# A change to a kernel

A Trainium2 kernel in Tile. Each change is traced through the code before it is run; then its result is given, and at the end why.

## The inputs

From the reference program:

~~~python
D_MODEL = 1024
BATCH = 1
SEQ = 512
DEPTH = 1
CHUNK = 64
HEAD_DIM = 64
D_A = 384
HEADS_A = D_A // HEAD_DIM
D_B = 256
HEADS_B = D_B // HEAD_DIM
D_C = 384
HEADS_C = D_C // HEAD_DIM
D_MIX = D_A + D_B + D_C
IN_COLS = 2 * D_A + 3 * D_B + 2 * D_C
CONV_A_WIDTH = 31
CONV_B_WIDTH = 3
SG_BLOCK = 128
PEER_HEADS = 8
D_KEY = 256
N_KEYS = 128
N_EXPERTS = N_KEYS * N_KEYS
TOPK = 16
PEER_BLOCK = 128
PLE_DIM = 256
EPS = 1e-6
DEPTH_2 = 2
N_MIXERS = 2
N_GLA = (DEPTH_2 + 1) // 2
N_MLA = DEPTH_2 // 2
GLA_HEADS = 4
GLA_DK = D_MODEL // 2 // GLA_HEADS
GLA_DV = D_MODEL // GLA_HEADS
GLA_GATE_RANK = 16
GLA_TAU = 16.0
GLA_CHUNK = 64
MLA_HEADS = 8
MLA_NOPE = 128
MLA_ROPE = 64
MLA_VDIM = 128
MLA_Q_RANK = 384
MLA_KV_RANK = 256
ROPE_THETA = 10000.0
Q_BLOCK = 128
D_FF = -(-8 * D_MODEL // (3 * 256)) * 256
_drawn_inputs = setup_inputs
def setup_inputs(seed=0):
    out = dict(first_inputs(seed))
    for name, value in second_inputs(seed + 1).items():
        if name != "x":
            out[name + "_2"] = value
    return out
def setup_inputs(seed=0):
    import zlib
    import numpy as np
    out = dict(_drawn_inputs(seed))
    spreads = {}
    factors = {'conv_a_b': 2.802,
     'ln_a_b': 6.004,
     'ln_c_g': 4.249,
     'ln_c_b': 8.0,
     'g_ffn': 4.868,
     'g_ple': 5.77,
     'norm_mix_2': 2.954,
     'norm_ffn_2': 3.144,
     'gla_g_out_2': 5.14,
     'mla_g_q_2': 8.0,
     'mla_g_kv_2': 8.0,
     'final_norm_2': 2.829}
    for name, (base, spread) in spreads.items():
        noise = np.random.default_rng([zlib.crc32(name.encode()), seed]).standard_normal(out[name].shape)
        drawn = base * np.exp(spread * noise) if base else spread * noise
        out[name] = __import__('jax').numpy.asarray(drawn.astype(out[name].dtype))
    for name, factor in factors.items():
        out[name] = (out[name] * factor).astype(out[name].dtype)
    return out
~~~

## The kernel

This version passes the check below. Parts that the changes do not touch are left out, as marked.

~~~python
from contextlib import ExitStack, contextmanager
import numpy as np
import concourse.bass as bass
import concourse.tile as tile
from concourse import mybir
from concourse.masks import make_identity
F32 = mybir.dt.float32
F32R = mybir.dt.float32r
BF16 = mybir.dt.bfloat16
I32 = mybir.dt.int32
U32 = mybir.dt.uint32
AF = mybir.ActivationFunctionType
ALU = mybir.AluOpType
AX = mybir.AxisListType
PSUM = bass.MemoryType.PSUM
DRAM = bass.MemoryType.DRAM
P = 128
S = 512
NT = S // P
# ... lines 20 to 25 stand in the diff
TOPK = 16
ROWS = [16 // (i + 1) for i in range(16)]
NCAND = sum(ROWS)
E2 = 128
GE = 4
# ... lines 31 to 35 left out
GH = 4
GCH = 64
LEVELS = (32, 16, 8, 4, 2, 1)
FULL = slice(0, S)
HALVES = (slice(0, S // 2), slice(S // 2, S))
HS = S // 2
EARLY = 4
MH = 8
# ... lines 44 to 50 stand in the diff
]
COFF = {}
_o = 0
for _n, _w in COLS:
    COFF[_n] = (_o, _w)
# ... lines 56 to 70 stand in the diff
        o = (u % self.ub) * P
# ... lines 72 to 78 stand in the diff
        self.gen = self.make(self.hs, sl)
        next(self.gen)
    def step(self):
        next(self.gen, None)
    def ready(self):
        if not self.hs:
            self.start(HALVES[0])
            self.step()
            self.step()
            self.start(HALVES[1])
        return self
def run(gen):
    for _ in gen:
        pass
def weave(gens, fill=(), every=1):
    gens, fill, n = list(gens), list(fill), 0
    while gens or fill:
        gens = [g for g in gens if next(g, g) is not g]
        n += 1
        if fill and (n % every == 0 or not gens):
            fill.pop(0)()
class Net:
    def __init__(self, ctx, tc, A):
        self.ctx, self.tc, self.nc, self.A = ctx, tc, tc.nc, A
# ... lines 103 to 109 left out
        self.np = pool("np", 1)
        self.mp = pool("mp", 4)
        self.pp = pool("pp", 1, space=PSUM)
        self.dp = pool("dp", 1, space=DRAM)
        self.ident = self.cp.tile([P, P], F32, tag="ident", name="ident")
# ... lines 115 to 124 left out
    def col(self, name, i, n=1):
        o = COFF[name][0] + i
        return self.cols[:, o : o + n]
    def g(self, dt=F32, name="g"):
        return self.gp.tile([P, S], dt, tag="g", name=self.nm(name))
    @contextmanager
    def phase(self, name):
        with self.tc.tile_pool(name=name, bufs=1) as pool:
            before, self.xp = self.xp, pool
            yield pool
            self.xp = before
    def e(self, tag, bufs, dt=F32):
        return self.xp.tile([P, S], dt, tag=tag, name=self.nm(tag), bufs=bufs)
    def small(self, w, dt=F32, tag="sm", bufs=4):
        return self.mp.tile([P, w], dt, tag=f"{tag}{w}", name=self.nm(tag), bufs=bufs)
    def ps(self, tag="mm", bufs=4):
# ... lines 141 to 151 stand in the diff
            c = slice(o, min(o + chunk, w))
            nc.scalar.copy(h[:, c], raw[:, c])
            nc.gpsimd.tensor_tensor(lo[:, c], raw[:, c], h[:, c].bitcast(F32), ALU.subtract)
        return h, lo
    def split(self, src, tag=None, bufs=1, tags=None):
        nc = self.nc
        if tags is not None:
            h, lo = (self.e(t, b, F32R) for t, b in tags)
        else:
            new = (lambda n: self.g(F32R, n)) if tag is None else (lambda n: self.e(tag + n, bufs, F32R))
            h, lo = new("h"), new("l")
        nc.scalar.copy(h, src)
        nc.vector.tensor_tensor(lo, src, h.bitcast(F32), ALU.subtract)
        return h, lo
    def mm3(self, out, w, x, start, stop):
        nc = self.nc
        nc.tensor.matmul(out, w[0], x[0], start=start, stop=False)
        nc.tensor.matmul(out, w[0], x[1], start=False, stop=False)
        nc.tensor.matmul(out, w[1], x[0], start=False, stop=stop)
    def proj(self, st, u0, xs, sl=FULL):
        out = self.ps()[:, : sl.stop - sl.start]
# ... lines 173 to 184 stand in the diff
            for n in range(KD):
                add(n, self.proj(st, u0 + n * len(xs), xs, sl), sl)
                if then is not None and sl.start and n in (1, 4):
                    then.step()
            if done is not None:
# ... lines 190 to 213 stand in the diff
                    nc.vector.tensor_tensor(acc, acc, q, ALU.add)
            out.append((acc, q))
        return out
    def sums(self, sq, ss=None):
        n = len(sq) * HS // P
        ss = self.psm()[:, :n] if ss is None else ss
        for t in range(n):
            acc, q = sq[t * P // HS]
            c = slice(t * P % HS, t * P % HS + P)
            self.nc.tensor.matmul(ss[:, t : t + 1], acc[:, c], self.ones, start=True, stop=False)
            self.nc.tensor.matmul(ss[:, t : t + 1], q[:, c], self.ones, start=False, stop=True)
# ... lines 225 to 242 stand in the diff
        rb = self.psm()[:, :w]
        for t in range(w // P):
            self.nc.tensor.transpose(
# ... lines 246 to 260 stand in the diff
        yield
        r = self.rsqrt(self.sums(sq), dim, (sl.stop - sl.start) // P)
        yield
        then(self.spread(r, sl))
    def normed(self, X, g, rb, hs, sl=FULL, sh=None):
        nc = self.nc
        for k, (h, lo) in enumerate(hs):
            for o in range(sl.start, sl.stop, HS):
# ... lines 269 to 277 left out
                else:
                    nc.scalar.activation(h[:, c], t, AF.Identity, bias=sh(k))
                    nc.vector.scalar_tensor_tensor(lo[:, c], t, sh(k), h[:, c].bitcast(F32), ALU.add, ALU.subtract)
    def scaled_split(self, x, g, tags=None):
        nc = self.nc
        h, lo = (self.g(F32R, n) for n in "hl") if tags is None else (self.e(t, b, F32R) for t, b in tags)
        nc.scalar.activation(h, x, AF.Copy, scale=g)
# ... lines 285 to 296 stand in the diff
        blk = self.col("blk", 0, 2)
        w = 2 * NT
        def stats(tiles):
            ss = self.psm()
            for c, y in enumerate(tiles):
                for t in range(NT):
                    o = c * w + 2 * t
# ... lines 304 to 325 stand in the diff
            out(o)
    def mixers(self, X, then=None):
        def add(n, p, sl):
            self.nc.vector.tensor_tensor(X[n][:, sl], X[n][:, sl], p, ALU.add)
        with self.phase("mx") as mx:
            ys, late, steps = self.mix(X, mx)
            self.proj_out(Stream(self, "w_out"), ys, late, add, then, steps)
# ... lines 333 to 345 stand in the diff
        nc.scalar.copy(rs, self.spread(rc))
        wsT = mx.tile([P, 6, P], F32, tag="wsT", name="wsT")
        nc.sync.dma_start(wsT, self.A["w_sT"])
# ... lines 349 to 364 stand in the diff
        yp = []
# ... lines 366 to 384 stand in the diff
        vp = [self.ps()[:, :384] for _ in range(NT)]
        for k0 in range(0, KD, KD // 2):
            for t in range(NT):
# ... lines 388 to 396 stand in the diff
            nc.vector.tensor_tensor(h6(v), h6(v), m[:, :, None].to_broadcast([P, 6, 64]), ALU.add)
            q = self.g(name="sq")
# ... lines 399 to 416 stand in the diff
            for k in range(1, 3):
# ... lines 418 to 454 stand in the diff
        g = lambda k: self.col("g_ffn", k)
        return Prep(self, lambda hs, sl: self.norm(X, D, lambda rb: self.normed(X, g, rb, hs, sl), sl))
    def peer(self, X, pre=None):
        nc, tc = self.nc, self.tc
        act_d = self.dp.tile([SPILL // GE, P, GE, S], F32, tag="act_d", name="act_d")
        g_d = self.dp.tile([S // GB, P, E2, GB], F32, tag="g_d", name="g_d")
        v3 = lambda a: a.rearrange("p (b t) -> p b t", t=GB)
        with self.phase("pk") as pk:
            a4_ = lambda: pk.tile([P, GE, S], F32, tag="a4", name=self.nm("a4"), bufs=2)
            pre = (pre or self.peer_norm(X)).ready()
# ... lines 465 to 495 left out
            with tc.tile_pool(name="pr", bufs=1) as pr:
# ... lines 497 to 515 left out
    def route(self, pre, pr, fill):
# ... lines 517 to 525 left out
        st = Stream(self, "w_q")
        qs, todo = {}, list(range(EARLY, 2 * HP))
        def evict(n, p, sl):
# ... lines 529 to 550 left out
        def pairs(h, V, I):
# ... lines 552 to 575 left out
            for t in range(NT):
                eq = pr.tile([P, NCAND, TOPK], BF16, tag="eq", name=self.nm("eq"), bufs=2)
                nc.vector.tensor_tensor(eq, i50, cb[:, t, None, :].to_broadcast([P, NCAND, TOPK]), ALU.is_equal)
                ws.append(pr.tile([P, NCAND, TOPK], F32, tag="w", name=self.nm("w"), bufs=NT))
# ... lines 580 to 584 left out
        for h in range(HP):
            V = pr.tile([P, NT, 2, TOPK], F32, tag="V", name=self.nm("V"), bufs=2)
            I = pr.tile([P, NT, 2, TOPK], U32, tag="I", name=self.nm("I"), bufs=2)
# ... lines 588 to 595 left out
        mx = self.small(NT * HP, tag="gm")
# ... lines 597 to 601 left out
        rc = self.small(NT * HP, tag="gr")
# ... lines 603 to 614 left out
        for _ in range(4):
            next(fill, None)
        outs = []
        for src, dt in ((e1f, BF16), (e2f, BF16), (vals.rearrange("p t h k -> p (t h k)"), F32)):
# ... lines 619 to 671 left out
                p = self.ps("gg", 2)
# ... lines 673 to 682 left out
    def ple(self, X, then=None):
        nc = self.nc
        with self.phase("pl"):
# ... lines 686 to 690 left out
            g = lambda k: self.col("g_ple", k)
            half = KD // 2
            xs = [self.scaled_split(X[k], g(k)) for k in range(half)]
            late = [(self.e("x", KD, F32R), self.e("x", KD, F32R)) for k in range(half)]
            st, se = Stream(self, "w_pg"), Stream(self, "w_pe")
            pe, part = [], []
            rs = self.e("rs", 1)
            def scale(rb):
# ... lines 699 to 711 stand in the diff
            def add(n, p, sl):
                if sl == FULL:
                    nc.vector.tensor_tensor(part[n], p, rs, ALU.mult)
                    return
                t = self.e("pg", 4)[:, sl]
                nc.vector.tensor_tensor(t, part[n][:, sl], p, ALU.add)
                nc.scalar.activation(t, t, AF.Sigmoid)
                nc.gpsimd.tensor_tensor(t, t, pe[n][:, sl], ALU.mult)
                late_.append((n, t, sl))
                if len(late_) > 2:
                    last(*late_.pop(0))
# ... lines 723 to 729 stand in the diff
        c = ad.tile([P, D], F32, tag="c", name="c")
        nc.sync.dma_start(c, self.A["c"].to_broadcast([P, D]))
        nc.scalar.activation(c, c, AF.Silu)
        for i in range(96):
            w = ad.tile([P, D], F32, tag="w", name=self.nm("aw"), bufs=2)
            nc.sync.dma_start(w, self.A["ada_w"][i])
            nc.vector.tensor_tensor_reduce(w, w, c, 1.0, 0.0, ALU.mult, ALU.add, self.mod[:, i : i + 1])
        nc.vector.tensor_tensor(self.mod, self.mod, self.col("ada_b", 0, 96), ALU.add)
# ... lines 738 to 755 left out
    def modulate(self, X, i, j):
# ... lines 757 to 759 left out
        return Prep(self, lambda hs, sl: self.norm(X, D, lambda rb: self.normed(X, g, rb, hs, sl, sh), sl))
    def gate_add(self, X, i, j):
        o = 48 * i + 24 * j + 16
        def add(n, p, sl):
            x = X[n][:, sl]
            self.nc.vector.scalar_tensor_tensor(x, p, self.mod[:, o + n : o + n + 1], x, ALU.mult, ALU.add)
# ... lines 766 to 771 stand in the diff
            for k in range(KD):
                q = self.np.tile([P, HS], F32, tag="sq", name=self.nm("sq"), bufs=5)
                nc.scalar.activation(q, X[k][:, sl], AF.Square)
                if k == 0:
                    sq, sg = q, self.np.tile([P, HS], F32, tag="m", name=self.nm("sg"), bufs=3)
                    nc.vector.tensor_scalar(sg, q, self.gf2[:, k : k + 1], None, ALU.mult)
                else:
                    nc.vector.scalar_tensor_tensor(sg, q, self.gf2[:, k : k + 1], sg, ALU.mult, ALU.add)
                    if k < KD - 1:
                        nc.vector.tensor_tensor(sq, sq, q, ALU.add)
            yield
            ss = self.psm()[:, : 2 * n]
            self.sums([(sq, q)], ss[:, :n])
            for t in range(n):
                nc.tensor.matmul(
# ... lines 787 to 804 stand in the diff
            self.proj_out(Stream(self, "gla_w_out"), ys, late, self.gate_add(X, 0, 0), then, steps)
    def gla_mix(self, pre, gl):
        nc = self.nc
        hs = pre.hs
# ... lines 809 to 812 left out
        wl, wlh, wll = self.e("o", 4), self.e("o", 4, F32R), self.e("o", 4, F32R)
# ... lines 814 to 818 left out
        sq, sv, sr = Stream(self, "gla_w_qk"), Stream(self, "gla_w_v"), Stream(self, "gla_w_r")
        qk = [None] * 2 * GH
        b = []
        vt = [[None, None] for _ in range(NT)]
        rs, os_, ys = [None] * 2 * GH, [None] * GH, []
        def evict(n, p, sl=FULL):
# ... lines 825 to 827 left out
        def qk_(n):
            return lambda: evict(n, self.proj(sq, n * KD, hs))
        vp = []
        def v_(n, half):
            def f():
                if half == 0:
                    vp[:] = [self.ps() for _ in range(NT)]
                for t, p in enumerate(vp):
                    sl = slice(t * P, (t + 1) * P)
                    for kk in range(half * KD // 2, (half + 1) * KD // 2):
                        w = sv.unit(n * 32 + 4 * kk, 4)
                        self.mm3(p, (hs[kk][0][:, sl], hs[kk][1][:, sl]), w, kk == 0, kk == KD - 1)
                    if half:
                        vt[t][n] = self.e("v", 8)
                        nc.scalar.copy(vt[t][n], p)
            return f
        def r_(n):
            def f():
                p = self.proj(sr, n * KD, hs)
# ... lines 847 to 860 stand in the diff
            nc.tensor.matmul(z, wg[:16, h * P : (h + 1) * P], glr[:16], start=True, stop=True)
            bg = self.col("gla_b_gate", h)
            b.append(self.e(f"h{h}", 4))
            lm.append(self.e("v", 8))
            nc.scalar.activation(b[h], z, AF.Abs, bias=bg)
            nc.vector.tensor_scalar(lm[h], z, bg, 0.0, ALU.add, ALU.min)
        for a in b:
            nc.scalar.activation(a, a, AF.Exp, scale=-1.0)
        for a in b:
            nc.scalar.activation(a, a, AF.Ln, bias=1.0)
        for a, m in zip(b, lm):
# ... lines 872 to 877 stand in the diff
        def chain(h):
            return self.gla_chain(gl, h, at[h], qk[2 * h + 1], b[h], el[h], vt, os_)
        def gate(h):
            o = os_[h]
            def then(rb):
                for dv in range(2):
                    nc.vector.scalar_tensor_tensor(o[dv], o[dv], self.col("gla_g_out", dv), rb, ALU.mult, ALU.mult)
                    nc.vector.tensor_tensor(o[dv], o[dv], rs[2 * h + dv], ALU.mult)
                    ys.append(self.split(o[dv], tags=((f"h{h}", 4), (f"h{h}", 4))))
            return self.norm(o, 256, then)
        def after(h, nxt):
# ... lines 889 to 895 stand in the diff
        weave([gate(1), chain(2)], [r_(4), r_(5)], 2)
        weave([gate(2), chain(3)], [r_(6), r_(7)], 2)
        late = []
        def rest():
            yield from gate(3)
            late.extend(ys[4:])
        return ys[:4], late, rest()
# ... lines 903 to 946 left out
        nc.scalar.activation(d, d, AF.Exp, scale=1.0 / 16)
# ... lines 948 to 950 left out
        nc.scalar.activation(bh, bh, AF.Exp, scale=1.0 / 16)
# ... lines 952 to 961 left out
        op = [self.ps("gg", 2), self.ps("gg", 2)]
# ... lines 963 to 1032 left out
        nc.scalar.activation(t, ang, AF.Sin, scale=0.5)
# ... lines 1034 to 1045 left out
    def mla(self, X, pre=None, then=None):
        with self.phase("ml") as ml:
            ys = self.mla_mix((pre or self.modulate(X, 1, 0)).ready(), ml)
            self.proj_out(Stream(self, "mla_w_out"), ys[:4], ys[4:], self.gate_add(X, 1, 0), then)
    def mla_mix(self, pre, ml):
        nc = self.nc
        st, sv, su = Stream(self, "mla_w_in"), Stream(self, "mla_w_v"), Stream(self, "mla_w_up", 13)
        lat = {}
        def evict(n, p, sl=FULL):
# ... lines 1055 to 1060 left out
        steps = self.norm(
# ... lines 1062 to 1077 left out
        steps = self.norm(lq, 384, lambda rb: self.normed(lq, lambda k: self.col("mla_g_q", k), rb, cq))
# ... lines 1079 to 1091 left out
        qr, qn, kn, ops, ys = {}, {}, {}, {}, []
# ... lines 1093 to 1101 left out
        def probs(j):
# ... lines 1103 to 1111 left out
            mx, sm, rc = (self.small(1, tag=t) for t in ("mx", "smx", "rcx"))
# ... lines 1113 to 1120 left out
        def turned(j, pe):
            n = j % NT + 1
            tp = self.psm()
            for k in range(n):
                ks = slice(k * P, (k + 1) * P)
                nc.tensor.transpose(tp[:, ks], pe[:, ks], self.ident)
            ph, pl = self.g(F32R, "ph"), self.g(F32R, "pl")
            n *= P
            nc.scalar.copy(ph[:, :n], tp[:, :n])
            nc.vector.tensor_tensor(pl[:, :n], tp[:, :n], ph[:, :n].bitcast(F32), ALU.subtract)
            return ph, pl
        def weighed(j, ph, pl):
            h, i = divmod(j, NT)
            sl = slice(i * P, (i + 1) * P)
            hsl = slice((h % 4) * P, (h % 4 + 1) * P)
            if i == 0:
                ops[h] = self.ps("gg", 2)
            for k in range(i + 1):
                ks = slice(k * P, (k + 1) * P)
                v = vh[k][h // 4]
                self.mm3(ops[h][:, sl], (v[0][:, hsl], v[1][:, hsl]), (ph[:, ks], pl[:, ks]), k == 0, k == i)
            if i == NT - 1:
                ys.append(self.split(ops.pop(h), "y", KD))
        k_nope(0)
        q_rope(0)
# ... lines 1146 to 1152 stand in the diff
                if h < MH:
                    if j % NT == 0 and h % 2 == 0:
                        q_rope(h)
                    elif j % NT == 1:
# ... lines 1157 to 1168 stand in the diff
            self.ffn_(X, i, pre, then)
    def ffn_(self, X, i, pre, then):
        nc = self.nc
        pre = (pre or self.modulate(X, i, 1)).ready()
        si = Stream(self, f"ffn_w_in{i}")
        add = self.gate_add(X, i, 1)
        gs, sg = [None] * FT, {}
        def evict(n, p, sl=FULL):
# ... lines 1177 to 1198 left out
    def output(self, X, out, pre=None):
        pre = (pre or self.ending(X, out)).ready()
        pre.step()
        pre.step()
    def ending(self, X, out):
        nc = self.nc
        def f(hs, sl):
            sq = self.squares(X, sl)
            ts = []
            for k in range(KD):
                ts.append(self.g(name="xg")[:, sl])
                nc.gpsimd.tensor_scalar(ts[k], X[k][:, sl], self.col("final_norm", k), None, ALU.mult)
            yield
            r = self.rsqrt(self.sums(sq), D, HS // P)
            yield
            for q in range(KD // 4):
                for j in range(HS // P):
                    tp = self.ps()
                    for k in range(4):
                        x = ts[4 * q + k][:, j * P : (j + 1) * P]
                        nc.tensor.transpose(tp[:, k * P : (k + 1) * P], x, self.ident)
                    o = self.g(name="o")
                    if j:
                        nc.vector.tensor_scalar(o, tp, r[:, j : j + 1], None, ALU.mult)
                    else:
                        nc.scalar.activation(o, tp, AF.Copy, scale=r[:, j : j + 1])
                    i = sl.start // P + j
                    nc.sync.dma_start(out[i * P : (i + 1) * P, q * S : (q + 1) * S], o)
        return Prep(self, f)
def body(tc, A, out):
    with ExitStack() as ctx:
        net = Net(ctx, tc, A)
        X = net.load_x("xT")
# ... lines 1232 to 1245 left out
def _units(w):
    k, n = w.shape
    return np.ascontiguousarray(w.reshape(k // P, P, n // P, P).transpose(2, 0, 1, 3)).reshape(-1, P, P)
# ... lines 1249 to 1252 left out
def _units_early(w):
    u = _units(w)
    n = EARLY * w.shape[0] // P
    first = u[:n].reshape(EARLY, -1, P, P).swapaxes(0, 1).reshape(n, P, P)
    return np.concatenate([first, u[n:]], 0)
def _units_parts(w):
    h = w.shape[0] // 2
    return np.concatenate([_units(w[:h]), _units(w[h:])], 0)
def _blocks(u, ub=UB):
    n = u.shape[0] // ub
    return np.ascontiguousarray(u.reshape(n, ub, P, P).transpose(0, 2, 1, 3)).reshape(n, P, ub * P)
def _constants():
# ... lines 1265 to 1271 left out
    masks[:, MASKS - 1, :] = np.where(i <= j, 0.0, -1.0e30)
    blk = np.stack([p < 64, p >= 64], 1).astype(np.float32)
    return inv[(p % 64) // 2][:, None], np.where(p % 2 == 0, -1.0, 1.0).astype(np.float32)[:, None], blk, masks
def _layout(I):
    inv, sign, blk, masks = _constants()
# ... lines 1277 to 1282 stand in the diff
        "mla_g_kv": c(I["mla_g_kv_2"]), "final_norm": c(I["final_norm_2"]), "ada_b": c(I["ada_b_2"]),
        "conv_a_w": I["conv_a_w"][0].reshape(31, 3, P).transpose(2, 1, 0).reshape(P, 93),
        "conv_b_w": I["conv_b_w"][0].reshape(3, 2, P).transpose(2, 1, 0).reshape(P, 6),
        "inv_freq": inv, "sign": sign, "blk": blk,
    }
    A = {"cols": np.concatenate([cols[n].reshape(P, w) for n, w in COLS], 1), "masks": masks}
    A["xT"] = I["x"][0].T.reshape(KD, P, S)
    A["pT"] = I["p"][0, 0].T.reshape(2, P, S)
# ... lines 1291 to 1305 stand in the diff
    A["keysT"] = I["sub_keys"][0].reshape(2 * HP, P, P).transpose(2, 0, 1)
    u = I["expert_u"][0].reshape(P, E2 // 2, 2, KD, P)
    A["expert_u"] = np.ascontiguousarray(u.transpose(1, 4, 2, 3, 0)).reshape(E2 // 2, P, UB * P)
    nb = UB // GE
    v = I["expert_v"][0].reshape(P, E2 // GE, GE, KD // nb, nb, P)[:, ORDER]
    A["expert_v"] = np.ascontiguousarray(v.transpose(1, 3, 0, 4, 2, 5)).reshape(-1, P, UB * P)
    A["w_pg"] = _blocks(_units_parts(I["w_pg"][0]))
# ... lines 1313 to 1340 left out
        for c, n, ub in zip("abc", FFN, (FFN[0], 2 * FFN[1], UB)):
# ... lines 1342 to 1344 left out
def kernel(**inputs):
# ... lines 1346 to 1349 left out
    A = {
# ... lines 1351 to 1358 left out
~~~

## The check

Each version is built for the chip and then run in the instruction-level simulator with its race detector on. The run must end, and the outputs must be finite and agree with the reference within bounds. A version can fail by a data race, a semaphore race, a deadlock, NaN or inf, wrong values, a read of memory that it has not written, or a refusal by the build. The simulator fills memory that was never written with NaN and refuses most reads of bytes that still belong to an earlier tile. Tile gives a tile its slot at its first write; tiles of one tag take their slots in the order in which the code first writes them, while other ready work may be reordered; a deadlock over slots is found when the kernel is built.

## Change 1, to the kernel above

~~~diff
--- before.py
+++ after.py
@@ -20,6 +20,7 @@
 D = 1024
 KD = D // P
 EPS = 1e-6
+SQ = 64.0 / 9
 UB = 16
 NEG = -3.0e38
 HP = 8
@@ -44,7 +45,7 @@
 FT = 22
 FFN = (11, 7, 4)
 COLS = [
-    ("g_mix", 8), ("conv_a_b", 3), ("ln_a_g", 3), ("ln_a_b", 3),
+    ("g_mix", 8), ("conv_a_b", 3), ("ln_a_g", 3), ("ln_a_b", 3), ("ln_c_g", 3), ("ln_c_b", 3),
     ("g_ffn", 8), ("g_ple", 8), ("g_final", 8), ("norm_mix", 16), ("norm_ffn", 16), ("gla_b_gate", 4),
     ("gla_g_out", 2), ("mla_g_q", 3), ("mla_g_kv", 2), ("final_norm", 8), ("ada_b", 96),
     ("conv_a_w", 93), ("conv_b_w", 6), ("inv_freq", 1), ("sign", 1), ("blk", 2),
@@ -56,15 +57,19 @@
     _o += _w
 NCOL = _o
 MASKS = 8
-POOL_TAPS = 5
 NMASK = MASKS * P
 class Stream:
     def __init__(self, net, name, ub=UB, chunk=8, loads=1):
-        self.net, self.ap, self.ub, self.chunk, self.loads, self.have = net, net.A[name], ub, chunk, loads, {}
+        self.net, self.ap, self.w, self.chunk, self.loads = net, net.A[name], ub * P, chunk * P, loads
+        self.ub, self.raw, self.have = ub, {}, {}
+    def fetch(self, b):
+        if b not in self.raw and b not in self.have:
+            self.raw[b] = self.net.load(self.ap[b], self.w, self.loads)
     def block(self, b):
         if b not in self.have:
+            self.fetch(b)
             self.have = {k: v for k, v in self.have.items() if k >= b - 1}
-            self.have[b] = self.net.load_split(self.ap[b], self.ub * P, self.chunk * P, self.loads)
+            self.have[b] = self.net.load_split(self.raw.pop(b), self.w, self.chunk)
         return self.have[b]
     def unit(self, u, n=1):
         h, lo = self.block(u // self.ub)
@@ -72,7 +77,7 @@
         return h[:, o : o + n * P], lo[:, o : o + n * P]
 class Prep:
     def __init__(self, net, make):
-        self.net, self.make, self.hs, self.gen = net, make, [], iter(())
+        self.net, self.make, self.hs, self.gen, self.later = net, make, [], iter(()), []
     def start(self, sl):
         if not self.hs:
             self.hs.extend((self.net.g(F32R, "h"), self.net.g(F32R, "l")) for _ in range(KD))
@@ -141,11 +146,13 @@
         return self.pp.tile([P, S], F32, tag=tag, name=self.nm(tag), bufs=bufs)
     def psm(self):
         return self.ps("sm", 2)
-    def load_split(self, src, w, chunk, loads):
-        nc = self.nc
+    def load(self, src, w, loads):
         raw = self.sp.tile([P, UB * P], F32, tag="raw", name=self.nm("raw"), bufs=3)
         for o in range(0, w, w // loads):
-            nc.sync.dma_start(raw[:, o : o + w // loads], src[:, o : o + w // loads])
+            self.nc.sync.dma_start(raw[:, o : o + w // loads], src[:, o : o + w // loads])
+        return raw
+    def load_split(self, raw, w, chunk):
+        nc = self.nc
         h = self.sp.tile([P, UB * P], F32R, tag="wh", name=self.nm("wh"))
         lo = self.sp.tile([P, UB * P], F32R, tag="wl", name=self.nm("wl"))
         for o in range(0, w, chunk):
@@ -173,12 +180,17 @@
         for k, (h, lo) in enumerate(xs):
             self.mm3(out, st.unit(u0 + k), (h[:, sl], lo[:, sl]), k == 0, k == len(xs) - 1)
         return out
-    def proj_out(self, st, xs, late, add, then=None, steps=iter(()), done=None):
+    def proj_out(self, st, xs, late, add, then=None, steps=iter(()), done=None, lag=0):
         nk = KD // 2
+        ps = []
         for n in range(KD):
-            add(n, self.proj(st, n * nk, xs), FULL)
+            ps.append(self.proj(st, n * nk, xs))
+            if n >= lag:
+                add(n - lag, ps[n - lag], FULL)
             next(steps, None)
         run(steps)
+        for n in range(KD - lag, KD):
+            add(n, ps[n], FULL)
         self.proj_halves(st, KD * nk, late, add, then, done)
     def proj_halves(self, st, u0, xs, add, then=None, done=None):
         for sl in HALVES:
@@ -190,24 +202,28 @@
                 done(sl)
             if then is not None:
                 then.start(sl)
-    def early(self, st, pre, evict):
+    def early(self, st, pre, evict, more=None):
         for sl in HALVES:
             ps = [self.ps()[:, :HS] for _ in range(EARLY)]
             for k, (h, lo) in enumerate(pre.hs):
                 for o in range(EARLY):
                     self.mm3(ps[o], st.unit(EARLY * k + o), (h[:, sl], lo[:, sl]), k == 0, k == KD - 1)
+                if more is not None:
+                    more(k, sl)
                 if sl.start == 0 and k in (1, 4):
                     pre.step()
             for o in range(EARLY):
                 evict(o, ps[o], sl)
-    def squares(self, xs, sl=FULL):
+    def squares(self, xs, sl=FULL, pin=False):
         nc = self.nc
         out = []
         for o in range(sl.start, sl.stop, HS):
             acc = None
             for k, x in enumerate(xs):
                 q = self.np.tile([P, HS], F32, tag="sq", name=self.nm("sq"), bufs=5)
-                nc.scalar.activation(q, x[:, o : o + HS], AF.Square)
+                ins = nc.scalar.activation(q, x[:, o : o + HS], AF.Square)
+                if pin:
+                    self.tc.keep_in_program_order(ins)
                 if acc is None:
                     acc = q
                 elif k < len(xs) - 1:
@@ -225,18 +241,21 @@
         return ss
     def rsqrt(self, ss, dim, w=NT):
         ms = self.small(w, tag="ms")
-        self.nc.vector.tensor_scalar(ms, ss[:, :w], 1.0 / dim, EPS, ALU.mult, ALU.add)
+        self.nc.vector.tensor_scalar(ms, ss[:, :w], SQ / dim, SQ * EPS, ALU.mult, ALU.add)
         return self.inv_sqrt(ms, w)
     def inv_sqrt(self, ms, w):
         v = self.nc.vector
-        y, a = (self.small(w, tag=t) for t in ("ry", "ra"))
+        y, a, b = (self.small(w, tag=t, bufs=n) for t, n in (("ry", 4), ("ra", 2), ("rb", 2)))
         yi = y.bitcast(I32)
         v.tensor_scalar(yi, ms.bitcast(I32), 1, None, ALU.logical_shift_right)
         v.tensor_scalar(yi, yi, -1.0, float(0x5F3759DF), ALU.mult, ALU.add)
-        for _ in range(3):
-            v.tensor_tensor(a, y, y, ALU.mult)
-            v.scalar_tensor_tensor(a, a, -0.5, ms, ALU.mult, ALU.mult)
-            v.scalar_tensor_tensor(y, a, 1.5, y, ALU.add, ALU.mult)
+        v.tensor_tensor(a, y, y, ALU.mult)
+        v.tensor_tensor(a, a, ms, ALU.mult)
+        v.scalar_tensor_tensor(b, a, -10.0 / 3, a, ALU.add, ALU.mult)
+        v.scalar_tensor_tensor(y, b, 5.0, y, ALU.add, ALU.mult)
+        v.tensor_tensor(a, y, y, ALU.mult)
+        v.scalar_tensor_tensor(a, a, -0.5 / SQ, ms, ALU.mult, ALU.mult)
+        v.scalar_tensor_tensor(y, a, 1.5, y, ALU.add, ALU.mult)
         return y
     def spread(self, r, sl=FULL):
         w = sl.stop - sl.start
@@ -246,15 +265,16 @@
                 rb[:, t * P : (t + 1) * P], r[:, t : t + 1].to_broadcast([P, P]), self.ident
             )
         return rb
-    def spread_heads(self, r):
-        nc = self.nc
+    def heads_rows(self, r):
         e = self.g(name="sh")
-        nc.vector.tensor_copy(
+        self.nc.vector.tensor_copy(
             e.rearrange("p (g c) -> p g c", c=64), r[:, : 2 * NT, None].to_broadcast([P, 2 * NT, 64])
         )
+        return e
+    def turned(self, e):
         rb = self.ps("gg", 2)
         for t in range(NT):
-            nc.tensor.transpose(rb[:, t * P : (t + 1) * P], e[:, t * P : (t + 1) * P], self.ident)
+            self.nc.tensor.transpose(rb[:, t * P : (t + 1) * P], e[:, t * P : (t + 1) * P], self.ident)
         return rb
     def norm(self, xs, dim, then, sl=FULL):
         sq = self.squares(xs, sl)
@@ -285,12 +305,12 @@
         nc.vector.scalar_tensor_tensor(lo, x, g, h.bitcast(F32), ALU.mult, ALU.subtract)
         return h, lo
     def load_x(self, name):
-        self.first = Stream(self, "w_in", 12, 6, 2)
+        self.first = Stream(self, "w_in", 12, 4, 3)
         xs = [self.g(name="x") for _ in range(KD)]
-        self.nc.scalar.dma_start(xs[0], self.A[name][0])
-        self.first.block(0)
-        for k in range(1, KD):
-            self.nc.scalar.dma_start(xs[k], self.A[name][k])
+        for k in range(KD):
+            self.nc.sync.dma_start(xs[k], self.A[name][k])
+            if k % 3 == 0:
+                self.first.fetch(k // 3)
         return xs
     def group_ln(self, ys, lng, lnb, func, out):
         nc = self.nc
@@ -304,22 +324,25 @@
                     nc.tensor.matmul(ss[:, o : o + 2], y[:, t * P : (t + 1) * P], blk, start=True, stop=True)
             return ss
         n = len(ys) * w
+        rows = lambda r: [self.heads_rows(r[:, c * w : (c + 1) * w]) for c in range(len(ys))]
         m = self.small(n, tag="lm")
         nc.vector.tensor_scalar(m, stats(ys)[:, :n], 1.0 / 64, None, ALU.mult)
+        es = rows(m)
         yield
         yc, q = [], []
         for c, y in enumerate(ys):
-            mb = self.spread_heads(m[:, c * w : (c + 1) * w])
+            mb = self.turned(es[c])
             yc.append(self.g(name="yc"))
             nc.vector.tensor_tensor(yc[c], y, mb, ALU.subtract)
             q.append(self.g(name="sq"))
             nc.scalar.activation(q[c], yc[c], AF.Square)
         yield
         yield
-        r = self.rsqrt(stats(q), 64, n)
+        es = rows(self.rsqrt(stats(q), 64, n))
+        yield
         yield
         for c in range(len(ys)):
-            rb = self.spread_heads(r[:, c * w : (c + 1) * w])
+            rb = self.turned(es[c])
             o = self.g(name="ln")
             nc.vector.scalar_tensor_tensor(o, yc[c], self.col(lng, c), rb, ALU.mult, ALU.mult)
             nc.scalar.activation(o, o, func, bias=self.col(lnb, c))
@@ -333,13 +356,13 @@
     def mix(self, X, mx):
         nc = self.nc
         st = self.first
-        xs, first = [], [self.ps() for _ in range(4)] + [self.ps("gg", 2) for _ in range(2)]
+        xs, first = [], [self.ps() for _ in range(EARLY)]
         for k in range(KD):
             xs.append(self.scaled_split(X[k], self.col("g_mix", k)))
             if k == KD - 2:
-                sq = self.squares(X)
-            for n in range(6):
-                self.mm3(first[n], st.unit(6 * k + n), xs[k], k == 0, k == KD - 1)
+                sq = self.squares(X, pin=True)
+            for n in range(EARLY):
+                self.mm3(first[n], st.unit(EARLY * k + n), xs[k], k == 0, k == KD - 1)
             if k == KD - 2:
                 rc = self.rsqrt(self.sums(sq), D)
         rs = self.e("rs", 1)
@@ -349,16 +372,17 @@
         nc.vector.memset(wsT[64:P, :, 0:64], 0.0)
         bs = mx.tile([P, 3, P], F32, tag="bs", name="bs")
         nc.sync.dma_start(bs, self.A["b_s"])
-        lng = mx.tile([P, 2, 384], F32, tag="lng", name="lng")
-        nc.sync.dma_start(lng, self.A["ln_c"].to_broadcast([P, 2, 384]))
-        u = 6 * KD
-        def z(tag, bufs):
+        one = mx.tile([P, 64], F32, tag="one", name="one")
+        nc.vector.memset(one, 1.0)
+        u = EARLY * KD
+        def prod():
             nonlocal u
             if first:
-                p = first.pop(0)
-            else:
-                p = self.proj(st, u, xs)
-                u += KD
+                return first.pop(0)
+            u += KD
+            return self.proj(st, u - KD, xs)
+        def z(tag, bufs):
+            p = prod()
             o = self.e(tag, bufs)
             nc.vector.tensor_tensor(o, p, rs, ALU.mult)
             return o
@@ -366,19 +390,28 @@
         for c in range(3):
             g = z("za", 3)
             nc.scalar.activation(g, g, AF.Sigmoid)
-            v = z("za", 3)
+            nc.gpsimd.tensor_tensor(g, g, rs, ALU.mult)
             y = mx.tile([P, 30 + S], F32, tag="yp", name=self.nm("yp"), bufs=3)
             nc.gpsimd.memset(y[:, :30], 0.0)
-            nc.vector.tensor_tensor(y[:, 30:], v, g, ALU.mult)
+            nc.vector.tensor_tensor(y[:, 30:], prod(), g, ALU.mult)
             yp.append(y)
         ya = []
         for c in range(3):
-            a, a2 = self.e("ca", 3), self.e("ca2", 3)
+            a = self.e("ca", 3)
             w = lambda k, c=c: self.col("conv_a_w", 31 * c + k)
             tap = lambda k, c=c: yp[c][:, k : k + S]
-            nc.scalar.activation(a2, tap(0), AF.Identity, bias=self.col("conv_a_b", c), scale=w(0))
-            ya.append((a, a2, w, tap))
-        uz = [z("zu", 3) for c in range(3)]
+            nc.scalar.activation(a, tap(0), AF.Identity, bias=self.col("conv_a_b", c), scale=w(0))
+            ya.append((a, w, tap))
+        w1 = self.psm()
+        for c in range(3):
+            for h in range(2):
+                nc.tensor.matmul(
+                    w1[64 * h : 64 * h + 64, c * P : (c + 1) * P], one, wsT[:, 2 * c + h, :], start=True, stop=True
+                )
+        for c in range(3):
+            nc.vector.scalar_tensor_tensor(
+                bs[:, c, :], w1[:, c * P : (c + 1) * P], self.col("ln_c_b", c), bs[:, c, :], ALU.mult, ALU.add
+            )
         vt = []
         h6 = lambda a: a.rearrange("p (h c) -> p h c", c=64)
         var = self.small(6 * NT, tag="vv")
@@ -388,9 +421,10 @@
                 sl = slice(t * P, (t + 1) * P)
                 for k in range(k0, k0 + KD // 2):
                     self.mm3(vp[t], (xs[k][0][:, sl], xs[k][1][:, sl]), st.unit(u + 3 * k, 3), k == 0, k == KD - 1)
+        u += 3 * KD
         for t, p in enumerate(vp):
             v = mx.tile([P, 384], F32, tag="vt", name=self.nm("vt"), bufs=NT)
-            nc.vector.tensor_scalar(v, p, rc[:, t : t + 1], None, ALU.mult)
+            nc.scalar.activation(v, p, AF.Copy, scale=rc[:, t : t + 1])
             m = self.small(6, tag="vm")
             nc.vector.tensor_reduce(m, h6(v), AX.X, ALU.add)
             nc.vector.tensor_scalar(m, m, -1.0 / 64, None, ALU.mult)
@@ -399,18 +433,22 @@
             nc.scalar.activation(q[:, :384], v, AF.Square)
             nc.vector.tensor_reduce(var[:, 6 * t : 6 * t + 6], h6(q[:, :384]), AX.X, ALU.add)
             vt.append(v)
+        uz = []
+        for c in range(3):
+            uz.append(self.e("zu", 3))
+            nc.scalar.copy(uz[c], prod())
+            nc.gpsimd.tensor_tensor(uz[c], uz[c], rs, ALU.mult)
         r = self.rsqrt(var, 64, 6 * NT)
         for t in range(NT):
             rb = r[:, 6 * t : 6 * t + 6, None].to_broadcast([P, 6, 64])
             nc.vector.tensor_tensor(h6(vt[t]), h6(vt[t]), rb, ALU.mult)
-            nc.gpsimd.tensor_tensor(vt[t], vt[t], lng[:, 0, :], ALU.mult)
-            nc.gpsimd.tensor_tensor(vt[t], vt[t], lng[:, 1, :], ALU.add)
-        u += 3 * KD
-        def short(c):
-            cg, xb, bg = (z("zb", 4) for _ in range(3))
+        def short(c, between=lambda: None):
+            cg, xb = z("zb", 4), z("zb", 4)
             y = mx.tile([P, 2 + S], F32, tag="yq", name=self.nm("yq"), bufs=1)
             nc.gpsimd.memset(y[:, :2], 0.0)
             nc.gpsimd.tensor_tensor(y[:, 2:], cg, xb, ALU.mult)
+            between()
+            bg = z("zb", 4)
             a = self.e("cb", 2)
             w = lambda k: self.col("conv_b_w", 3 * c + k)
             nc.vector.tensor_scalar(a, y[:, 0:S], w(0), None, ALU.mult)
@@ -418,37 +456,35 @@
                 nc.vector.scalar_tensor_tensor(a, y[:, k : k + S], w(k), a, ALU.mult, ALU.add)
             nc.gpsimd.tensor_tensor(a, a, bg, ALU.mult)
             return a
-        ys = [self.split(short(0))]
-        for c in range(3):
-            mp = self.psm()
-            for h in range(2):
-                for t in range(NT):
-                    nc.tensor.matmul(
-                        mp[64 * h : 64 * h + 64, t * P : (t + 1) * P],
-                        vt[t][:, c * P + 64 * h : c * P + 64 * h + 64], wsT[:, 2 * c + h, :],
-                        start=True, stop=True,
-                    )
-            o = self.e("sg", 3)
-            nc.vector.tensor_tensor(
-                o.rearrange("p (t i) -> p t i", t=NT), mp.rearrange("p (t i) -> p t i", t=NT),
-                bs[:, c, None, :].to_broadcast([P, NT, P]), ALU.add,
-            )
-            nc.gpsimd.tensor_tensor(o, o, uz[c], ALU.mult)
-            ys.append(self.split(o))
+        sg = []
+        def spatial():
+            for c in range(3):
+                mp = self.psm()
+                for h in range(2):
+                    for t in range(NT):
+                        nc.tensor.matmul(
+                            mp[64 * h : 64 * h + 64, t * P : (t + 1) * P],
+                            vt[t][:, c * P + 64 * h : c * P + 64 * h + 64], wsT[:, 2 * c + h, :],
+                            start=True, stop=True,
+                        )
+                o = self.e("sg", 3)
+                nc.vector.scalar_tensor_tensor(
+                    o.rearrange("p (t i) -> p t i", t=NT), mp.rearrange("p (t i) -> p t i", t=NT),
+                    self.col("ln_c_g", c), bs[:, c, None, :].to_broadcast([P, NT, P]), ALU.mult, ALU.add,
+                )
+                nc.gpsimd.tensor_tensor(o, o, uz[c], ALU.mult)
+                sg.append(o)
         free = [(("za", 3), ("za", 3)), (("zu", 3), ("zu", 3)), (("zb", 4), ("zb", 4)), (("zb", 4), ("zb", 4))]
         late = []
         out = lambda o: late.append(self.split(o, tags=free[len(late)]))
-        out(short(1))
+        ys = [self.split(short(0))]
+        b1 = short(1, spatial)
+        ys += [self.split(o) for o in (sg[0], sg[1], b1)]
+        out(sg[2])
         done = []
-        for a, a2, w, tap in ya:
-            for k in range(1, POOL_TAPS):
-                t = self.e("ct", 2)
-                nc.gpsimd.tensor_tensor(t, tap(k), w(k).to_broadcast([P, S]), ALU.mult)
-                nc.gpsimd.tensor_tensor(a2, a2, t, ALU.add)
-            nc.vector.tensor_scalar(a, tap(POOL_TAPS), w(POOL_TAPS), None, ALU.mult)
-            for k in range(POOL_TAPS + 1, 31):
+        for a, w, tap in ya:
+            for k in range(1, 31):
                 nc.vector.scalar_tensor_tensor(a, tap(k), w(k), a, ALU.mult, ALU.add)
-            nc.vector.tensor_tensor(a, a, a2, ALU.add)
             done.append(a)
         return ys, late, self.group_ln(done, "ln_a_g", "ln_a_b", AF.Silu, out)
     def peer_norm(self, X):
@@ -699,13 +735,12 @@
                 nc.scalar.copy(rs, rb)
                 self.normed(X[half:], lambda k: g(half + k), rb, late)
             steps = self.norm(X, D, scale)
+            next(steps)
             for n in range(KD):
                 p = self.proj(se, n * 2, ps_)
                 pe.append(self.e("pe", KD))
                 nc.scalar.copy(pe[n], p)
                 part.append(self.e("part", KD))
-                if n % 2:
-                    next(steps, None)
             late_ = []
             def last(n, t, sl):
                 nc.vector.tensor_tensor(X[n][:, sl], X[n][:, sl], t, ALU.add)
@@ -723,7 +758,7 @@
             def done(sl):
                 while late_:
                     last(*late_.pop(0))
-            self.proj_out(st, xs, late, add, then, done=done)
+            self.proj_out(st, xs, late, add, then, steps, done, 2)
     def ada(self, ad):
         nc = self.nc
         self.mod = self.cp.tile([P, 96], F32, tag="mod", name="mod")
@@ -766,6 +801,7 @@
         return add
     def between(self, X):
         gf = lambda k: self.col("g_final", k)
+        row = []
         def f(hs, sl):
             nc = self.nc
             n = HS // P
@@ -787,18 +823,24 @@
                     ss[:, n + t : n + t + 1], sg[:, t * P : (t + 1) * P], self.ones, start=True, stop=True
                 )
             ms = self.small(2 * n, tag="ms")
-            nc.vector.tensor_scalar(ms[:, :n], ss[:, :n], 1.0 / D, EPS, ALU.mult, ALU.add)
+            nc.vector.tensor_scalar(ms[:, :n], ss[:, :n], SQ / D, SQ * EPS, ALU.mult, ALU.add)
             nc.vector.tensor_scalar(ms[:, n:], ms[:, :n], EPS, None, ALU.mult)
-            nc.vector.scalar_tensor_tensor(ms[:, n:], ss[:, n:], 1.0 / D, ms[:, n:], ALU.mult, ALU.add)
+            nc.vector.scalar_tensor_tensor(ms[:, n:], ss[:, n:], SQ / D, ms[:, n:], ALU.mult, ALU.add)
             y = self.inv_sqrt(ms, 2 * n)
             yield
             sh = lambda k: self.mod[:, k : k + 1]
             self.normed(X, lambda k: self.gsf[:, k : k + 1], self.spread(y[:, n:], sl), hs, sl, sh)
-            rb = self.spread(y[:, :n], sl)
-            for k in range(KD):
-                x = X[k][:, sl]
-                nc.vector.scalar_tensor_tensor(x, x, gf(k), rb, ALU.mult, ALU.mult)
-        return Prep(self, f)
+            if sl.start == 0:
+                row.append(self.g(name="rb"))
+            rb = row[0][:, sl]
+            nc.scalar.copy(rb, self.spread(y[:, :n], sl))
+            def own():
+                for k in range(KD):
+                    x = X[k][:, sl]
+                    nc.vector.scalar_tensor_tensor(x, x, gf(k), rb, ALU.mult, ALU.mult)
+            pre.later.append(own)
+        pre = Prep(self, f)
+        return pre
     def gla(self, X, pre=None, then=None):
         with self.phase("gl") as gl:
             ys, late, steps = self.gla_mix((pre or self.modulate(X, 0, 0)).ready(), gl)
@@ -847,14 +889,19 @@
                 rs[n] = self.e("r", 4)
                 nc.scalar.activation(rs[n], p, AF.Silu)
             return f
-        self.early(sq, pre, evict)
-        p = self.ps()
-        for k in range(KD):
+        zp = []
+        def low(k, sl):
+            if k == 0:
+                zp.append(self.psm()[:16, :HS])
             c = slice(k * 16, k * 16 + 16)
-            self.mm3(p[:16], (wlh[:, c], wll[:, c]), hs[k], k == 0, k == KD - 1)
+            self.mm3(zp[-1], (wlh[:, c], wll[:, c]), (hs[k][0][:, sl], hs[k][1][:, sl]), k == 0, k == KD - 1)
+        self.early(sq, pre, evict, low)
         glr = self.e("v", 8)
-        nc.scalar.copy(glr[:16], p[:16])
+        for z, sl in zip(zp, HALVES):
+            nc.scalar.copy(glr[:16, sl], z)
         qk_(4)()
+        for f in pre.later:
+            f()
         lm = []
         for h in range(GH):
             z = self.psm()
@@ -872,6 +919,7 @@
             nc.vector.tensor_tensor(m, m, a, ALU.subtract)
             nc.vector.tensor_tensor_scan(a, rm, m, 0.0, ALU.mult, ALU.add)
         qk_(5)()
+        qk_(6)()
         at, el = [None] * GH, [None] * GH
         def decay(h):
             return self.gla_decay(h, b[h], qk[2 * h], qk[2 * h + 1], masks, at, el)
@@ -889,7 +937,7 @@
             yield from gate(h)
             yield
             yield from chain(nxt)
-        weave([decay(0)], [qk_(6), qk_(7), v_(0, 0)], 2)
+        weave([decay(0)], [qk_(7), v_(0, 0)], 2)
         weave([decay(1)], [v_(0, 1), v_(1, 0)], 3)
         weave([decay(2), chain(0)], [v_(1, 1), r_(0), r_(1)], 2)
         weave([decay(3), after(0, 1)], [r_(2), r_(3)], 3)
@@ -1146,7 +1194,7 @@
         q_nope(0)
         n = MH * NT
         pes, pts = {}, {}
-        for j in range(n + 2):
+        for j in range(n + 3):
             if j < n:
                 pes[j] = probs(j)
                 h = j // NT + 1
@@ -1157,12 +1205,12 @@
                         k_nope(h)
                     elif j % NT == 2:
                         q_nope(h)
-            if 0 <= j - 1 < n:
-                pts[j - 1] = turned(j - 1, pes.pop(j - 1))
-            if j - 2 >= 0:
-                if j - 2 == 4 * NT:
+            if 0 <= j - 2 < n:
+                pts[j - 2] = turned(j - 2, pes.pop(j - 2))
+            if j - 3 >= 0:
+                if j - 3 == 4 * NT:
                     run(values(1))
-                weighed(j - 2, *pts.pop(j - 2))
+                weighed(j - 3, *pts.pop(j - 3))
         return ys
     def ffn(self, X, i, pre=None, then=None):
         with self.phase("ff"):
@@ -1277,6 +1325,7 @@
     c = lambda a: np.asarray(a, np.float32).reshape(-1, P).T
     cols = {
         "g_mix": c(I["g_mix"]), "conv_a_b": c(I["conv_a_b"]), "ln_a_g": c(I["ln_a_g"]), "ln_a_b": c(I["ln_a_b"]),
+        "ln_c_g": c(I["ln_c_g"]), "ln_c_b": c(I["ln_c_b"]),
         "g_ffn": c(I["g_ffn"]), "g_ple": c(I["g_ple"]),
         "g_final": c(I["g_final"]), "norm_mix": c(I["norm_mix_2"]), "norm_ffn": c(I["norm_ffn_2"]),
         "gla_b_gate": c(I["gla_b_gate_2"]), "gla_g_out": c(I["gla_g_out_2"]), "mla_g_q": c(I["mla_g_q_2"]),
@@ -1291,15 +1340,14 @@
     w = I["w_in"][0]
     t = lambda o, i: w[:, o + i * P : o + (i + 1) * P]
     order = [t(o, c) for c in range(3) for o in (384, 0)]
-    order += [t(1536, c) for c in range(3)]
+    u = _units(np.concatenate([t(1536, c) for c in range(3)], 1))
     v = np.ascontiguousarray(w[:, 1920:].reshape(KD, P, 3, P).transpose(0, 2, 1, 3)).reshape(-1, P, P)
     after = [t(o, c) for c in range(2) for o in (1024, 1280, 768)]
-    first = _units(np.concatenate(order[:6], 1)).reshape(6, KD, P, P).swapaxes(0, 1).reshape(-1, P, P)
-    rest = [_units(np.concatenate(order[6:], 1)), v, _units(np.concatenate(after, 1))]
-    A["w_in"] = _blocks(np.concatenate([first] + rest, 0), 12)
-    A["ln_c"] = np.stack([I["ln_c_g"][0], I["ln_c_b"][0]])[None]
+    A["w_in"] = _blocks(
+        np.concatenate([_units_early(np.concatenate(order, 1)), v, u, _units(np.concatenate(after, 1))], 0), 12
+    )
     w = I["w_out"][0]
-    A["w_out"] = _blocks(_units_parts(np.concatenate([w[384:512], w[640:1024], w[512:640], w[0:384]], 0)))
+    A["w_out"] = _blocks(_units_parts(np.concatenate([w[384:512], w[640:896], w[512:640], w[896:1024], w[0:384]], 0)))
     A["w_sT"] = I["w_s"][0].transpose(2, 0, 1)
     A["b_s"] = np.repeat(I["b_s"][0].reshape(3, 2, P), 64, 1).transpose(1, 0, 2)
     A["w_q"] = _blocks(_units_early(I["w_q"][0]))
~~~

### Trace

1. The diff, hunk by hunk.
 - `SQ = 64.0 / 9`; two new `COLS` entries; `POOL_TAPS` removed.
 - `Stream` gains `fetch` and `raw`, with `w` and `chunk` in elements. `Prep` gains `later`.
 - `load_split` becomes `load` (tag `raw`, 3 slots) plus the split (`wh`, `wl`).
 - `proj_out` gains `lag`, `early` gains `more`, `squares` gains `pin`.
 - `rsqrt`/`inv_sqrt`: new iteration, tags `ra` and `rb`, 2 slots each.
 - `spread_heads` splits into `heads_rows` and `turned`; `group_ln` gets three rows at once.
 - `load_x`: all DMAs on sync, three blocks fetched.
 - `mix`: four early products, `prod`, `one`, `w1`, folded layer-norm gain and bias, `uz` after `v`, `spatial`, no GpSimd taps.
 - `ple`: norm steps move into `proj_out` with lag 2.
 - `between`: `row` and `own` in `later`.
 - `gla_mix`: `low` in `early`, `qk_(6)` moved.
 - `mla_mix`: the pipeline is one stage deeper.
 - `_layout`: columns, `w_in` and `w_out` order.

2. Does `inv_sqrt` still converge? The input is now M = 64/9·m. With a = y²M, the first update is y(5 − 10a/3 + a²) = y(15 − 10a + 3a²)/3. At a = 1 the factor is 8/3, so y = (8/3)/√M = 1/√m. The bit seed is within about 3.5%, so a cubic step leaves about 1e-4. The last step uses `-0.5 / SQ`, giving −0.5·m·y², then +1.5: plain Newton, error near 1e-8. In `between`, the second half is SQ·EPS·(ss/D+EPS) + SQ·sg/D, scaled throughout. The printed callers all scale.

3. Stream. `load_x` fetches blocks 0, 1, 2 at k = 0, 3, 6: three raw slots. Each DMA covers 1536/3 = 512 columns, and 3 × 512 fills w. `block(0)` in `mix` pops raw 0 and splits in chunks of 512, so block 3's fetch finds a slot once split 0 has read it. Body lines between `load_x` and the mixers are left out.

4. Unit numbers of `w_in`. Early part: 8·4 = 32 units, `unit(EARLY * k + n)`, matching `_units_early`. `u` = 32. Six products are taken: four popped, two projected, so `u` = 48. `v` reads 48+3k, three at a time, block 4 then block 5, none crossing 12. `u += 3 * KD` gives 72; `uz` takes 72..95, and the two `short` calls take 96..143. Host order is order, v, u, after; 144 = 12·12. Inside `short` the order cg, xb, bg matches 1024, 1280, 768.

5. Gating: g = sigmoid(p·rs), then g·rs on GpSimd (both SBUF), then `prod()` × g on Vector with one PSUM input. That is v·rs·sigmoid. In PSUM, `first` holds all 4 `mm` slots; the c = 2 projections take slots already read at c = 0. GpSimd touches no PSUM: `uz` is copied out by Scalar first.

6. Folded norm: g·(W v̂) + b·ΣW + b_s. `w1[64h:64h+64, cP:]` = onesᵀ·wsT[:, 2c+h, :], the row sums, after the `wsT` memset. `one` is set before. Columns 0..383 of one bank are written, each by a start-and-stop matmul, and exactly those are read. Channel c·128+p sits on partition p in `mp`, and `c(I["ln_c_b"])` puts it there. Each Vector instruction has one PSUM tensor. The algebra holds.

7. Tags in `mix`. `zb` (4): cg0, xb0, bg0, cg1, then xb1 waits for cg0, read by the first product. `yq` has one slot, with y0's readers all earlier. `sg` 3, `cb` 2 suffice. `za` and `zu` are dead before their reuse by `out`. `ys` is b0, sg0, sg1, b1, and late is sg2 then the three conv tiles; `w_out` rows 384:512, 640:896, 512:640, 896:1024, 0:384 agree. For the `g` tag, group_ln now peaks near 8+8+3+3+3+3 = 28. In SBUF, `ca2`, `ct` and `lng` go, while `one` adds 256 B.

8. `pin`: `self.tc.keep_in_program_order(ins)` names a call whose definition is not printed. As an ordering on Scalar it waits for `sq` slots freed by Vector adds of earlier squares, which wait on nothing later.

9. `ple`: does `add(0)` read `rs` before it is written? `next(steps)` reaches yield 1; n = 0 reaches yield 2; n = 1 runs `scale`, writing `rs` and `late`. At n = 2 `add(0)` runs. The lag is exactly enough. Three products are live, of 4 `mm` slots. The tail adds 6 and 7 before `proj_halves` reads `part`.

10. `between`: `own` scales X later. Two steps at n = 1, 4 finish half 0; `early` steps at k = 1, 4 finish half 1, so `pre.later` holds two closures when called after `qk_(4)()`. `rb` is local to each generator call, and `row` is made at `sl.start == 0`. X is next updated by `gate_add`, later. `g` at that point: 8+16+1 = 25.

11. `low` holds `zp[0]` in one of the 2 `sm` slots through half 0 and half 1. In the steps, `ss` and the two spreads each need one slot, one after another, and each is read before the next. Would they be made to wait for `zp[0]`'s slot? Slots come from a free pool at first write, so the other slot serves. `zp[1]` at half 1 takes it after the `rb` copy. No `sm` tile is asked for before the two copies into `glr`. Each group keeps its own bank, so interleaved starts clear nothing of each other.

12. `weave([decay(0)], [qk_(7), v_(0, 0)], 2)`: `v_(0, 0)` now takes all four `mm` slots at n = 4 instead of 6 and holds them until `v_(0, 1)`. A `mm` request in decay's fifth or sixth step would block. `gla_decay` is left out; nothing printed shows such a request. `qk_(4)` to `qk_(7)` keep rising unit order.

13. `mla_mix`: at j = 2 three `pe` tiles are live; `turned(0)` follows, and `weighed(0)` at j = 3. The last trip, j = 34, does `weighed(31)`; `values(1)` runs at j = 19, before `weighed(16)`. The tag of `pe` is in left-out lines.

14. `group_ln`'s extra yield is absorbed by eight `next` calls and `run(steps)`. `turned` uses `gg` with 2 slots, each read by Vector before the third needs one.

15. Weighing. No printed line gives a fault. The riskiest new access is `zp[0]` held in a two-slot PSUM tag across `pre.step()`, closed by the one-at-a-time use of the other slot in `f`. Next are the left-out `gla_decay`, the slots of `pe`, and the unseen `keep_in_program_order`. The forecast is a pass, with a slot deadlock as the main residual.

Verdict before the run: it passes the check (chance of passing: 80 in 100).

### Result

The version passed the check.

## Why change 1 passed

A near version read memory that it had not written, or went out of bounds:

~~~text
RuntimeError: Attempt to read data for sbuf tensor rs2285_14989 (id: 1700) accessed memory that's potentially conflicting with
  - aw2262_14934 (line 764, 
~~~

From that version to this one:

~~~diff
--- before.py
+++ after.py
@@ -181,10 +181,15 @@
             self.mm3(out, st.unit(u0 + k), (h[:, sl], lo[:, sl]), k == 0, k == len(xs) - 1)
         return out
-    def proj_out(self, st, xs, late, add, then=None, steps=iter(()), done=None):
+    def proj_out(self, st, xs, late, add, then=None, steps=iter(()), done=None, lag=0):
         nk = KD // 2
+        ps = []
         for n in range(KD):
-            add(n, self.proj(st, n * nk, xs), FULL)
+            ps.append(self.proj(st, n * nk, xs))
+            if n >= lag:
+                add(n - lag, ps[n - lag], FULL)
             next(steps, None)
         run(steps)
+        for n in range(KD - lag, KD):
+            add(n, ps[n], FULL)
         self.proj_halves(st, KD * nk, late, add, then, done)
     def proj_halves(self, st, u0, xs, add, then=None, done=None):
@@ -754,5 +759,5 @@
                 while late_:
                     last(*late_.pop(0))
-            self.proj_out(st, xs, late, add, then, steps, done)
+            self.proj_out(st, xs, late, add, then, steps, done, 2)
     def ada(self, ad):
         nc = self.nc
~~~

The weak place is `ple`. There `add(n, p, FULL)` computes `part[n] = p * rs`, while `rs` is written only by `scale`, the last part of `steps`.

`norm` yields twice before it calls `then`. `next(steps)` before the loop reaches the first yield, the one after n = 0 the second, and the one after n = 1 runs `nc.scalar.copy(rs, rb)`. With `lag` = 2, `if n >= lag` first holds at n = 2, so `add(0)` is traced after the write. Tile can then order the read behind it. The last two products are added after `run(steps)` and before `proj_halves`.

The near version called `add(0)` and `add(1)` straight after their projections, before any write of `rs`. Its message names `rs` as the tensor read and the `ada` weight tile `aw` as the tile whose bytes conflict. That fits an unwritten `rs` on bytes that tile had used; that `add(0)` is the read that stopped is likely. Both differing hunks serve only this delay. The deciding rule, no read before the traced write, comes from the checker's terms and the message.

On a chip. No chip run of this version is shown, and a pass in the simulator leaves that open.

The trace in hindsight. The forecast was right, and step 9 decided it: "The lag is exactly enough" recounts correctly, with three products live in four `mm` slots.

Step 7 has a false count: "peaks near 8+8+3+3+3+3 = 28". The first three row tiles are dead when the second three are made, so X 8, `ys` 8, rows 3, `yc` 3 and `q` 3 give at most 25. The conclusion on space is unchanged.

Steps 8, 12 and 13 rested on lines not printed (`keep_in_program_order`, `gla_decay`, the tag of `pe`), and step 3 on left-out body lines. The pass settles these doubts for build and simulator. Step 15 ranked `zp[0]` riskiest; the near version's failure lay in step 9's lines instead.

To carry over. When a generator that writes a tile is moved from before a loop into it, count its yields against the iterations and check that the first consumer is traced after the step that writes the tile.
